# A change to a kernel

A Trainium2 kernel in Tile for eight cores. Each change is traced through the code before it is run; then its result is given, and at the end why.

## The inputs

From the reference program:

~~~python
D_MODEL = 1024
BATCH = 1
SEQ = 1024
DEPTH = 1
D_MIX = D_MODEL
CONV_CH = D_MIX // 2
CONV_GROUPS = 8
N_HEADS = 8
HEAD_DIM = 64
ATT_CH = N_HEADS * HEAD_DIM
CONV_WIDTH = 31
GRID_W = 64
MAX_KH = 8
KW = 16
EPS = 1e-6
PROJ_OUT = 3 * CONV_CH + 4 * ATT_CH
kernel_name = "hybrid_conformer_conv_natten_block"
_first_inputs = setup_float32
_narrow_inputs = setup_float32
_drawn_inputs = setup_float32
def setup_float32(seed: int = 0) -> dict:
    key = jax.random.key(0)
    ks = jax.random.split(key, 16)
    f32 = jnp.float32
    nrm = lambda k, s: jax.random.normal(k, s, f32)
    return {
        "x": nrm(ks[0], (BATCH, SEQ, D_MODEL)),
        "ln_g": 1.0 + 0.01 * nrm(ks[1], (DEPTH, D_MODEL)),
        "w_in": nrm(ks[2], (DEPTH, D_MODEL, PROJ_OUT)) * D_MODEL ** -0.5,
        "b_in": 0.01 * nrm(ks[3], (DEPTH, PROJ_OUT)),
        "dw_w": nrm(ks[4], (DEPTH, CONV_WIDTH, CONV_CH)) * CONV_WIDTH ** -0.5,
        "dw_b": 0.01 * nrm(ks[5], (DEPTH, CONV_CH)),
        "cln_g": 1.0 + 0.01 * nrm(ks[6], (DEPTH, CONV_CH)),
        "cln_b": 0.01 * nrm(ks[7], (DEPTH, CONV_CH)),
        "pw_w": nrm(ks[8], (DEPTH, CONV_CH, CONV_CH)) * CONV_CH ** -0.5,
        "pw_b": 0.01 * nrm(ks[9], (DEPTH, CONV_CH)),
        "rpb": 0.02 * nrm(ks[10], (DEPTH, N_HEADS, 2 * MAX_KH - 1, 2 * KW - 1)),
        "gn_conv_g": 1.0 + 0.01 * nrm(ks[11], (DEPTH, CONV_CH)),
        "gn_att_g": 1.0 + 0.01 * nrm(ks[12], (DEPTH, ATT_CH)),
        "w_out": nrm(ks[13], (DEPTH, D_MIX, D_MODEL)) * D_MIX ** -0.5,
        "final_g": 1.0 + 0.01 * nrm(ks[14], (D_MODEL,)),
    }
def setup_float32(seed=0):
    import zlib
    import numpy as np
    out = dict(_first_inputs(seed))
    spreads = {}
    factors = {'ln_g': 5.827,
     'dw_b': 29.293,
     'cln_g': 62.635,
     'cln_b': 64.0,
     'pw_b': 45.797,
     'rpb': 8.0,
     'gn_conv_g': 62.548,
     'gn_att_g': 64.0,
     'final_g': 33.043,
     'b_in': 6.355}
    for name, (base, spread) in spreads.items():
        noise = np.random.default_rng([zlib.crc32(name.encode()), seed]).standard_normal(out[name].shape)
        drawn = base * np.exp(spread * noise) if base else spread * noise
        out[name] = __import__('jax').numpy.asarray(drawn.astype(out[name].dtype))
    for name, factor in factors.items():
        out[name] = (out[name] * factor).astype(out[name].dtype)
    return out
def setup_float32(seed=0):
    out = dict(_narrow_inputs(seed))
    wider = {'cln_g': 8.97,
     'cln_b': 9.09,
     'pw_b': 8.93,
     'gn_conv_g': 8.89,
     'gn_att_g': 9.11,
     'final_g': 6.47}
    for name, times in wider.items():
        mean = out[name].mean()
        out[name] = (mean + times * (out[name] - mean)).astype(out[name].dtype)
    return out
def setup_float32(seed=0):
    import zlib
    import numpy as np
    out = dict(_drawn_inputs(seed))
    spreads = {}
    factors = {}
    for name, (base, spread) in spreads.items():
        noise = np.random.default_rng([zlib.crc32(name.encode()), seed]).standard_normal(out[name].shape)
        drawn = base * np.exp(spread * noise) if base else spread * noise
        out[name] = __import__('jax').numpy.asarray(drawn.astype(out[name].dtype))
    for name, factor in factors.items():
        out[name] = (out[name] * factor).astype(out[name].dtype)
    return out
def setup_inputs():
    return {k: jnp.asarray(v).astype(jnp.bfloat16) for k, v in setup_float32(0).items()}
~~~

## The kernel

This version passes the check below.

~~~python
from concourse import mybir, bass
from concourse.replica_groups import logical_to_physical_core_id, get_dma_mask_from_physical
AF = mybir.ActivationFunctionType
ALU = mybir.AluOpType
BF = mybir.dt.bfloat16
F32 = mybir.dt.float32
EPS = 1e-6
EIGHT = ("core_a", "core_b", "hbm")
MASK = 30000.0
ORDER = """
qk10 tanh vev qk00 ld6 th1 vbc u2 qk11 prep qk01 cv0 qk02 cv1 qk12 qk03 qk13 kev0 cv2 kev1
qev0 cv3 qev1 s10 cv4 m10 s11 e10 cv5 m11 s02 e11 cv6 m02 s01 e02 cv7 m01 s00 uA
t02 m00 t11 pA02 uD s03 s12 e00 m03 z10 pA11 usend m12 t00 e03 z11 pD00 e12 mu z12
cent e01 t12 z13 cent2 pD12 vr zc1 z00 lv vt rv zea1 cn z01 vpA vg zg1 z02 zeb1
v_ vpB vc z03 zec1 t10 ea zc0 zs1 t01 a00 eb s13 pD01 t03 m13 zea0 a01 pD03 a02
e13 pD10 zg0 a03 zeb0 a10 t13 sq0 pwb pD13 ox1 zec0 ms0 a11 ec zs0 a12 lr0 ac a13
pw rr0 oz0 zsend sq1 yt0 ms1 oz1 y2 ys0 ox0 lr1 gs yz oa0 lg rg rr1 yc0 oc0
yc1 yt1 ys1 oc1 fj0 fp0 oa1 fr0 mine0 fj1 gat0 fp1 fr1 mine1 gat1
"""
def input_shard_spec():
    return {
        "x": (None, EIGHT, None),
        "dw_w": (None, None, EIGHT),
        "dw_b": (None, EIGHT),
        "gn_att_g": (None, EIGHT),
        "gn_conv_g": (None, EIGHT),
        "rpb": (None, EIGHT, None, None),
    }
def kernel(tc, ins, outs):
    nc = tc.nc
    out = outs[0]
    with tc.sbuf_pool(name="sbuf", bufs=1) as sb, tc.psum_pool(name="ps", bufs=8) as pp:
        _body(tc, nc, ins, out, sb, pp)
def _body(tc, nc, ins, out, sb, pp):
    V, S, G, T = nc.vector, nc.scalar, nc.gpsimd, nc.tensor
    cnt = [0]
    def psf():
        cnt[0] += 1
        return pp.tile([128, 512], F32, name=f"ps{cnt[0]}", tag="ps")
    def psb():
        cnt[0] += 1
        return pp.tile([128, 1024], BF, name=f"ps{cnt[0]}", tag="ps")
    def st(shape, dt, name):
        return sb.tile(shape, dt, name=name)
    def ts(out, in0, s1, s2, op0, op1=None, eng=V):
        if op1 is None:
            eng.tensor_scalar(out=out, in0=in0, scalar1=s1, scalar2=None, op0=op0)
        else:
            eng.tensor_scalar(out=out, in0=in0, scalar1=s1, scalar2=s2, op0=op0, op1=op1)
    def tt(out, in0, in1, op, eng=V):
        eng.tensor_tensor(out=out, in0=in0, in1=in1, op=op)
    hn = [st([128, 2, 8, 128], BF, f"hn{i}") for i in range(4)]
    hm = [st([128, 2, 128], BF, f"hm{i}") for i in range(4)]
    uR = st([128, 4, 128], BF, "uR")
    zR = st([128, 4, 128], BF, "zR")
    yA = [st([128, 4, 64], BF, f"yA{w}") for w in range(2)]
    ev = [st([128, 8, 512], BF, f"ev{w}") for w in range(2)]
    mine = [e[:, 0] for e in ev]
    with tc.manual_schedule(), tc.collective(replica_groups=[list(range(8))],
                                             shared_outs=[t[:] for t in hn + [uR, zR] + yA + ev], sems=18) as cc:
        xs = st([128, 1024], BF, "xs")
        nc.sync.dma_start(out=xs[:, 0:512], in_=ins["x"][0, :, 0:512])
        nc.scalar.dma_start(out=xs[:, 512:1024], in_=ins["x"][0, :, 512:1024])
        S.preload_act_table_set("natural_log_exp_and_others")
        rp = st([15, 31], BF, "rp")
        NROW = 48
        prow = st([NROW, 128], BF, "prow")
        lrow = st([8, 128], BF, "lrow")
        V.memset(prow[:], 0.0)
        nc.sync.dma_start(out=rp[:], in_=ins["rpb"][0, 0])
        nc.sync.dma_start(out=lrow[:], in_=ins["ln_g"][0].rearrange("(k p) -> k p", p=128))
        pid = nc.sync.partition_id()
        csl = bass.ds(pid * 64, 64)
        wv = ins["w_in"][0].rearrange("(k p) (b c) -> p k b c", p=128, b=7)
        wqkv = st([128, 8, 192], BF, "wqkv")
        wab = st([128, 8, 128], BF, "wab")
        wz = st([128, 8, 128], BF, "wz")
        pid2 = nc.scalar.partition_id()
        csl2 = bass.ds(pid2 * 64, 64)
        nc.scalar.dma_start(out=wab[:, :, 64:128], in_=wv[:, :, 1, csl2])
        nc.scalar.dma_start(out=wab[:, :, 0:64], in_=wv[:, :, 0, csl2])
        E = nc.dram_tensor("rpb_pad", [16, 80], BF)
        gf0 = st([128, 960], BF, "gf0")
        rpp = st([16, 80], BF, "rpp")
        V.memset(rpp[:], MASK)
        warm = st([128, 512], BF, "warm")
        V.memset(warm[:], 0.0)
        def heat(n):
            wp = psf()
            for _ in range(n):
                T.matmul(wp[:], warm[:, 0:128], warm[:], start=True, stop=True)
        heat(9)
        ident = st([128, 128], BF, "ident")
        G.memset(ident[:], 1.0)
        G.affine_select(out=ident[:], in_=ident[:], pattern=[[-1, 128]], compare_op=ALU.is_equal, fill=0.0, base=0, channel_multiplier=1)
        flip = st([128, 4, 32], BF, "flip")
        G.memset(flip[:], 1.0)
        G.affine_select(out=flip[:], in_=flip[:], pattern=[[32, 4], [1, 32]], compare_op=ALU.is_equal, fill=0.0, base=-127, channel_multiplier=1)
        di = st([128, 48], mybir.dt.int32, "di")
        for p in range(4):
            G.iota(di[32 * p:32 * p + 32, :], pattern=[[1, 48]], base=-8, channel_multiplier=-1)
        eps = st([128, 1], F32, "eps")
        V.memset(eps[:], EPS)
        u2 = st([128, 528], BF, "u2")
        V.memset(u2[:, 0:8], 0.0)
        V.memset(u2[:, 520:528], 0.0)
        m2 = st([128, 128], BF, "m2")
        V.memset(m2[0:64, :], 1.0 / 64)
        V.memset(m2[64:128, :], EPS / 64)
        ones512 = st([128, 128], BF, "ones512")
        V.memset(ones512[:], 1.0 / 512)
        rm = st([128, 12], BF, "rm")
        V.memset(rm[:], MASK)
        for p in range(4):
            V.memset(rm[32 * p:32 * p + 32, p:p + 8], 0.0)
        vp = st([128, 10, 128], BF, "vp")
        V.memset(vp[:, :, 64:128], 1.0)
        junk = st([128, 512], F32, "junk")
        junk2 = st([128, 512], BF, "junk2")
        ssa = st([128, 1], F32, "ssa")
        ssb = st([128, 1], F32, "ssb")
        V.tensor_tensor_reduce(out=junk2[:], in0=xs[:, 0:512], in1=xs[:, 0:512], scale=1.0, scalar=0.0, op0=ALU.mult, op1=ALU.add, accum_out=ssb[:])
        nc.sync.dma_start(out=wqkv[:, :, 128:192], in_=wv[:, :, 5, csl])
        ts(rpp[0:15, 24:55], rp[:], -1.0, None, ALU.mult)
        nc.sync.dma_start(out=E[:, :], in_=rpp[:])
        nc.sync.dma_start(out=gf0[:], in_=bass.AP(E[:, :].tensor, 0, [[80, 4], [1, 32], [1, 960]]))
        nc.sync.dma_start(out=prow[0:7, 0:64], in_=ins["b_in"][0].rearrange("(b c) -> b c", b=7)[:, csl])
        nc.sync.dma_start(out=prow[12:43, 0:64], in_=ins["dw_w"][0])
        for i, nm in enumerate(("dw_b", "gn_att_g", "gn_conv_g")):
            nc.sync.dma_start(out=prow[7 + i:8 + i, 0:64], in_=ins[nm][0:1])
        ss = st([128, 1], F32, "ss")
        rstd = st([128, 1], F32, "rstd")
        S.activation(junk[:], xs[:, 512:1024], AF.Square, accum_out=ssa[:])
        lps = psb()
        T.transpose(lps[:, 0:8], lrow[:], ident[0:8, 0:8])
        lng = st([128, 8], F32, "lng")
        tt(ss[:], ssa[:], ssb[:], ALU.add)
        S.activation(rstd[:], ss[:], AF.Ln, bias=eps[:], scale=1.0 / 1024)
        S.activation(rstd[:], rstd[:], AF.Exp, scale=-0.5)
        dhi = st([128, 128], BF, "dhi")
        dlo = st([128, 128], BF, "dlo")
        ts(dhi[:], ident[:], rstd[:], None, ALU.mult)
        V.scalar_tensor_tensor(out=dlo[:], in0=ident[:], scalar=rstd[:], in1=dhi[:], op0=ALU.mult, op1=ALU.subtract)
        V.tensor_copy(lng[:], lps[:, 0:8])
        for half in range(2):
            ps = psf()
            for kk in range(4):
                k = half * 4 + kk
                for n_, d_ in enumerate((dhi, dlo)):
                    T.matmul(ps[:, 128 * kk:128 * kk + 128], xs[:, 128 * k:128 * k + 128], d_[:], start=(n_ == 0), stop=(n_ == 1))
            if half == 1:
                heat(10)
            for i in range(2):
                pi = half * 2 + i
                tt(hm[pi][:], ps[:, 256 * i:256 * i + 256].rearrange("p (k t) -> p k t", k=2),
                   lng[:, 2 * pi:2 * pi + 2].unsqueeze(2).to_broadcast([128, 2, 128]), ALU.mult)
                inc = cc.remote_dma_broadcast_einops(hn[pi][:], hm[pi][:], remote_sem=cc.sems[pi], repeat="R p k t -> S p k R t")
                cc.wait_inc(cc.sems[pi], inc, acquire=[hn[pi][:]])
        gate = st([1, 2], BF, "gate")
        nc.sync.dma_start(out=gate[:], in_=hm[3][0:1, 0, 0:2])
        for b in range(2):
            nc.sync.dma_start(out=wqkv[:, :, 64 * b:64 * b + 64], in_=wv[:, :, 3 + b, csl])
        nc.sync.dma_start(out=wz[:, :, 0:64], in_=wv[:, :, 6, csl])
        nc.sync.dma_start(out=wz[:, :, 64:128], in_=wv[:, :, 2, csl])
        pw = st([128, 4, 512], BF, "pw")
        nc.sync.dma_start(out=pw[:], in_=ins["pw_w"][0].rearrange("(p j) n -> p j n", j=4))
        cgb = st([128, 12], BF, "cgb")
        for i, nm in enumerate(("cln_g", "cln_b")):
            nc.sync.dma_start(out=cgb[:, 4 * i:4 * i + 4], in_=ins[nm][0].rearrange("(p j) -> p j", j=4))
        pbr = st([1, 512], BF, "pbr")
        nc.sync.dma_start(out=pbr[:], in_=ins["pw_b"][0:1])
        ones1 = st([1, 128], BF, "ones1")
        G.memset(ones1[:], 1.0)
        wo = [st([128, 4, 1024], BF, f"wo{i}") for i in range(2)]
        for i in range(2):
            nc.sync.dma_start(out=wo[i][:], in_=ins["w_out"][0, 512 * i:512 * i + 512].rearrange("(p j) n -> p j n", j=4))
        gf = st([128, 512], BF, "gf")
        for h in range(2):
            nc.sync.dma_start(out=gf[64 * h:64 * h + 64, :], in_=ins["final_g"][512 * h:512 * h + 512].partition_broadcast(64))
        id2 = st([128, 64], BF, "id2")
        tt(id2[:], ident[:, 0:64], ident[:, 64:128], ALU.add)
        V.tensor_copy(prow[:, 64:128], prow[:, 0:64])
        pps = psb()
        T.transpose(pps[:, 0:NROW], prow[:], ident[0:NROW, 0:NROW])
        pc = st([128, NROW], F32, "pc")
        V.tensor_copy(pc[:], pps[:, 0:NROW])
        wq = st([128, 17, 2], BF, "wq")
        for s in range(2):
            sl = slice(64 * s, 64 * s + 64)
            for o in range(2):
                c0 = 12 - o - s
                ts(wq[sl, :, o], pc[sl, c0:c0 + 34].rearrange("p (m o) -> p m o", o=2)[:, :, 0], 0.5, None, ALU.mult)
        cw = st([128, 34, 64], BF, "cw")
        tt(cw[:], id2[:].unsqueeze(1).to_broadcast([128, 34, 64]),
           wq[:].rearrange("p m o -> p (m o)").unsqueeze(2).to_broadcast([128, 34, 64]), ALU.mult, eng=G)
        bz = st([128, 3], F32, "bz")
        for (o, col, gcol) in ((0, 6, 8), (64, 2, 9)):
            sl = slice(o, o + 64)
            V.tensor_copy(bz[sl, 0:1], pc[sl, col:col + 1])
            V.tensor_copy(bz[sl, 1:2], pc[sl, gcol:gcol + 1])
        hbb = st([128, 1], F32, "hbb")
        ts(hbb[:], pc[:, 1:2], 0.5, None, ALU.mult)
        dt_ = st([128, 48], F32, "dt_")
        V.tensor_copy(dt_[:], di[:])
        cm = [st([128, 48], BF, f"cm{w}") for w in range(2)]
        for w in range(2):
            o1 = (ALU.is_lt, -8.5) if w == 0 else (ALU.is_gt, 7.5)
            o2 = (ALU.is_gt, 7.5) if w == 0 else (ALU.is_lt, -8.5)
            esl = slice(24, 48) if w == 0 else slice(0, 24)
            tmp = st([128, 24], BF, f"cmt{w}")
            ts(cm[w][:], dt_[:], o1[1], MASK, o1[0], ALU.mult)
            ts(tmp[:], dt_[:, esl], o2[1], MASK, o2[0], ALU.mult)
            tt(cm[w][:, esl], cm[w][:, esl], tmp[:], ALU.add)
        NK = [384, 512, 512, 384]
        OFF = [0, 384, 896, 1408]
        TOFF = [0, 384, 896, 1408]
        D0 = [4, 0, 0, 0]
        DN = [8, 12, 12, 8]
        BP = [0, 0, 4, 0]
        tb = [st([128, 1792], BF, f"tb{w}") for w in range(2)]
        for w in range(2):
            for j in range(4):
                b0 = OFF[j] + DN[j] * 32
                lo, hi = (0, BP[j]) if BP[j] else (DN[j], 16)
                V.memset(tb[w][:, b0 + 8 * lo:b0 + 8 * hi], MASK)
        idp = st([128, 128], BF, "idp")
        V.tensor_copy(idp[:].rearrange("p (w r c) -> p r w c", w=2, c=32), ident[:].rearrange("p (r w c) -> p r w c", w=2, c=32))
        pair = st([128, 128], F32, "pair")
        V.tensor_copy(pair[:, 0:64], id2[:])
        V.tensor_copy(pair[:, 64:128], id2[:])
        bd = st([128, 8, 16], BF, "bd")
        V.memset(bd[:], 1.0 / 64)
        G.affine_select(out=bd[:], in_=bd[:], pattern=[[-16, 8], [0, 16]], compare_op=ALU.is_ge, fill=0.0, base=0, channel_multiplier=1)
        G.affine_select(out=bd[:], in_=bd[:], pattern=[[16, 8], [0, 16]], compare_op=ALU.is_ge, fill=0.0, base=15, channel_multiplier=-1)
        gt = st([128, 12, 48], BF, "gt")
        gr = st([128, 12, 48], BF, "gr")
        def table_flip():
            for i in range(2):
                gps = psf()
                T.matmul(gps[:, 0:288], flip[:].rearrange("p a b -> p (a b)"), gf0[:].rearrange("p (d e) -> p d e", e=80)[:, 6 * i:6 * i + 6, 0:48], start=True, stop=True)
                S.copy(gt[:, 6 * i:6 * i + 6].rearrange("p d e -> p (d e)"), gps[:, 0:288])
            tt(gr[:], gt[:], rm[:].unsqueeze(2).to_broadcast([128, 12, 48]), ALU.add)
        def table(w):
            be = 40 if w == 0 else 0
            for j in range(4):
                src = gr if j in (1, 2) else gt
                n = DN[j]
                d = slice(D0[j], D0[j] + n)
                nA = n * 32
                tt(tb[w][:, OFF[j]:OFF[j] + nA].rearrange("p (r c) -> p r c", c=32), src[:, d, 8:40],
                   cm[w][:, 8:40].unsqueeze(1).to_broadcast([128, n, 32]), ALU.add)
                bo = OFF[j] + nA + 8 * BP[j]
                tt(tb[w][:, bo:bo + 8 * n].rearrange("p (r c) -> p r c", c=8), src[:, d, be:be + 8],
                   cm[w][:, be:be + 8].unsqueeze(1).to_broadcast([128, n, 8]), ALU.add)
        S.preload_act_table_set("exp_and_others")
        pv = psf()
        pab = [psf(), psf()]
        pwp = st([128, 4, 4, 128], BF, "pwp")
        H = [slice(0, 512), slice(512, 1024)]
        def hk(k):
            return hn[k // 2][:, k % 2].rearrange("p r t -> p (r t)")
        for k in range(8):
            if k == 3:
                table_flip()
                table(0)
                table(1)
            ho = hk(k).rearrange("p (n o) -> p o n", o=2)
            for b in (1, 0):
                for s_ in range(2):
                    T.matmul(pab[b][64 * s_:64 * s_ + 64, :], wab[:, k, 64 * b:64 * b + 64], ho[:, 1 - s_], start=(k == 0), stop=(k == 7))
            for hf in range(2):
                T.matmul(pv[64 * hf:64 * hf + 64, :], wqkv[:, k, 128:192], hk(k)[:, H[hf]], start=(k == 0), stop=(k == 7))
        th = st([128, 512], BF, "th")
        qT = st([64, 1024], BF, "qT")
        kT = st([64, 1024], BF, "kT")
        vs = st([128, 512], BF, "vs")
        vb = st([128, 2, 8, 8], BF, "vb")
        ops = {}
        pq = {}
        def op_(name):
            def deco(f):
                ops[name] = f
                return f
            return deco
        @op_("tanh")
        def _():
            S.activation(th[:], pab[1][:], AF.Tanh, bias=hbb[:], scale=0.5)
        @op_("ld6")
        def _():
            S.preload_act_table_set("natural_log_exp_and_others")
        @op_("th1")
        def _():
            ts(th[:], th[:], 1.0, None, ALU.add)
        @op_("u2")
        def _():
            V.scalar_tensor_tensor(out=u2[:, 8:520], in0=pab[0][:], scalar=pc[:, 0:1], in1=th[:], op0=ALU.add, op1=ALU.mult)
        def qk(hf, c):
            if c == 0:
                pq[hf] = psf()
            for k in (2 * c, 2 * c + 1):
                T.matmul(pq[hf][:], wqkv[:, k, 0:128], hk(k)[:, H[hf]], start=(k == 0), stop=(k == 7))
        def kev(hf):
            S.activation(kT[:, H[hf]], pq[hf][64:128, :], AF.Identity, bias=pc[64:128, 4:5])
        def qev(hf):
            ts(qT[:].rearrange("p (w r c) -> p r w c", w=2, c=32)[:, 8 * hf:8 * hf + 8],
               pq[hf][0:64, :].rearrange("p (r w c) -> p r w c", w=2, c=32), pc[0:64, 3:4], -0.125, ALU.add, ALU.mult)
        for hf in range(2):
            for c in range(4):
                ops[f"qk{hf}{c}"] = lambda hf=hf, c=c: qk(hf, c)
            ops[f"kev{hf}"] = lambda hf=hf: kev(hf)
            ops[f"qev{hf}"] = lambda hf=hf: qev(hf)
        @op_("vev")
        def _():
            ts(vs[:].rearrange("p (w r c) -> p r w c", w=2, c=32), pv[:].rearrange("p (r w c) -> p r w c", w=2, c=32),
               pc[:, 5:6], None, ALU.add)
        @op_("vbc")
        def _():
            vsv = vs[:].rearrange("p (w r c) -> p w r c", w=2, c=32)
            G.tensor_copy(vb[:, 0], vsv[:, 1, :, 0:8])
            G.tensor_copy(vb[:, 1], vsv[:, 0, :, 24:32])
        pvt = [None]
        @op_("vt")
        def _():
            pvt[0] = psb()
            for w in range(2):
                for rb in range(2):
                    i = 2 * w + rb
                    T.transpose(pvt[0][:, 128 * i:128 * i + 128], vs[:, 256 * w + 128 * rb:256 * w + 128 * rb + 128], ident[:])
            for w in range(2):
                for hf in range(2):
                    T.transpose(pvt[0][64 * hf:64 * hf + 64, 512 + 64 * w:576 + 64 * w], vb[64 * hf:64 * hf + 64, w].rearrange("p r c -> p (r c)"),
                                ident[64 * hf:64 * hf + 64, 64 * hf:64 * hf + 64])
        @op_("vpA")
        def _():
            for w in range(2):
                S.copy(vp[:, 5 * w:5 * w + 4, 0:64].rearrange("p (h r) c -> p r h c", h=2),
                       pvt[0][:, 256 * w:256 * w + 256].rearrange("p (r h c) -> p r h c", r=2, h=2))
        @op_("vpB")
        def _():
            V.tensor_copy(vp[:].rearrange("p (w k) c -> p w k c", w=2)[:, :, 4, 0:64], pvt[0][:, 512:640].rearrange("p (w c) -> p w c", w=2))
        kv = kT[:].rearrange("p (r c) -> p r c", c=64)
        A0 = [0, 0, 1, 2]
        NA = [2, 3, 3, 2]
        pj = {}
        pts = {}
        av = {}
        sp = {}
        BR = [(0, 8), (0, 16), (0, 16), (8, 16)]
        sbt = {}
        def s_mm(w, j):
            bc = 32 if w == 0 else 24
            na, a0 = NA[j], A0[j]
            b0, b1 = BR[j]
            s_ps = sp[w, j] = psf()
            lq = qT[:, 512 * w + 128 * j:512 * w + 128 * j + 128]
            T.matmul(s_ps[:, 0:128 * na], lq, kv[:, 4 * a0:4 * (a0 + na), 32 * w:32 * w + 32], start=True, stop=True)
            T.matmul(s_ps[:, 128 * na:128 * na + 8 * (b1 - b0)], lq, kv[:, b0:b1, bc:bc + 8], start=True, stop=True)
        def smx(w, j):
            off = TOFF[j]
            m = 128 * NA[j] + 8 * (BR[j][1] - BR[j][0])
            sbj = sbt[w, j] = st([128, m], F32, f"s{w}{j}")
            mx = sbt[w, j, 1] = st([128, 1], F32, f"mx{w}{j}")
            V.tensor_tensor_reduce(out=sbj[:], in0=sp[w, j][:, 0:m], in1=tb[w][:, off:off + m], scale=1.0, scalar=3.0e38,
                                   op0=ALU.add, op1=ALU.min, accum_out=mx[:])
        def sexp(w, j):
            m = 128 * NA[j] + 8 * (BR[j][1] - BR[j][0])
            p_ = pj[w, j] = st([128, m], BF, f"p{w}{j}")
            S.activation(p_[:], sbt[w, j][:], AF.Exp, bias=sbt[w, j, 1][:], scale=-1.0)
        def ptr(w, j):
            na = NA[j]
            n = 128 * na
            b0, b1 = BR[j]
            ptp = psb()
            for c in range(na):
                T.transpose(ptp[:, 128 * c:128 * c + 128], pj[w, j][:, 128 * c:128 * c + 128], ident[:])
            T.transpose(ptp[8 * b0:8 * b1, n:n + 128], pj[w, j][:, n:n + 8 * (b1 - b0)], ident[:])
            pts[w, j] = ptp
        def pte(w, j, eng):
            na = NA[j]
            n = 128 * na
            b0, b1 = BR[j]
            ptp = pts[w, j]
            pt = pts[w, j] = st([128, n + 128], BF, f"pt{w}{j}")
            cp = V.tensor_copy if eng == "D" else S.copy
            if b1 - b0 < 16:
                cp(pt[:, 0:n], ptp[:, 0:n])
                cp(pt[8 * b0:8 * b1, n:n + 128], ptp[8 * b0:8 * b1, n:n + 128])
            else:
                cp(pt[:], ptp[:, 0:n + 128])
        def av_(w, j):
            na, a0 = NA[j], A0[j]
            if w not in av:
                av[w] = psf()
            pt = pts[w, j]
            for c in range(na + 1):
                ch = 5 * w + (a0 + c if c < na else 4)
                kk = slice(8 * BR[j][0], 8 * BR[j][1]) if c == na else slice(0, 128)
                T.matmul(av[w][:, 128 * j:128 * j + 128], vp[kk, ch, :], pt[kk, 128 * c:128 * c + 128], start=(c == 0), stop=(c == na))
        for w in range(2):
            for j in range(4):
                ops[f"s{w}{j}"] = lambda w=w, j=j: s_mm(w, j)
                ops[f"m{w}{j}"] = lambda w=w, j=j: smx(w, j)
                ops[f"e{w}{j}"] = lambda w=w, j=j: sexp(w, j)
                ops[f"t{w}{j}"] = lambda w=w, j=j: ptr(w, j)
                ops[f"pD{w}{j}"] = lambda w=w, j=j: pte(w, j, "D")
                ops[f"pA{w}{j}"] = lambda w=w, j=j: pte(w, j, "A")
                ops[f"a{w}{j}"] = lambda w=w, j=j: av_(w, j)
        an = {}
        def sq_(w):
            an[w, "sq"] = st([128, 512], BF, f"sq{w}")
            S.activation(an[w, "sq"][:], av[w][:], AF.Square)
        def ms_(w):
            an[w] = psf()
            T.matmul(an[w][:], m2[:], an[w, "sq"][:], start=True, stop=True)
        def lr_(w):
            an[w, "lr"] = st([64, 512], F32, f"lr{w}")
            S.activation(an[w, "lr"][:], an[w][0:64, :], AF.Ln)
        def rr_(w):
            an[w, "rr"] = st([64, 512], BF, f"rr{w}")
            S.activation(an[w, "rr"][:], an[w, "lr"][:], AF.Exp, scale=-0.5)
        def oz_(w):
            an[w, "oz"] = st([64, 512], BF, f"oz{w}")
            tt(an[w, "oz"][:].rearrange("p (r c) -> p r c", c=32), av[w][0:64, :].rearrange("p (r c) -> p r c", c=32),
               zs[0:64, :].rearrange("p (r c) -> p r c", c=64)[:, :, 32 * w:32 * w + 32], ALU.mult)
        def yt_(w):
            an[w, "y"] = st([64, 512], BF, f"yT{w}")
            tt(an[w, "y"][:], an[w, "oz"][:], an[w, "rr"][:], ALU.mult)
        def ysend(w):
            inc = cc.remote_dma_broadcast_einops(yA[w][:], an[w, "y"][:].rearrange("p (s f) -> p s f", s=8), remote_sem=cc.sems[6 + w],
                                                 rearrange="R (p j) S f -> S (R p) j f", sizes={"j": 4})
            cc.wait_inc(cc.sems[6 + w], inc, acquire=[yA[w][:]])
        for nm, f in (("sq", sq_), ("ms", ms_), ("lr", lr_), ("rr", rr_), ("oz", oz_), ("yt", yt_), ("ys", ysend)):
            for w in range(2):
                ops[f"{nm}{w}"] = lambda f=f, w=w: f(w)
        zc = st([128, 1024], BF, "zc")
        ze = st([128, 1024], F32, "ze")
        zt = st([128, 1024], BF, "zt")
        zs = st([128, 1024], BF, "zs")
        zp = {}
        def z_mm(hf, c):
            if c == 0:
                zp[hf] = psf()
            for k in (2 * c, 2 * c + 1):
                T.matmul(zp[hf][:], wz[:, k, :], hk(k)[:, H[hf]], start=(k == 0), stop=(k == 7))
        def zc_(hf):
            ts(zc[:, H[hf]], zp[hf][:], bz[:, 0:1], -40.0, ALU.add, ALU.max)
        def ze1(hf):
            S.activation(ze[:, H[hf]], zc[:, H[hf]], AF.Exp, scale=-1.0)
        def ze2(hf):
            S.activation(ze[:, H[hf]], ze[:, H[hf]], AF.Ln, bias=1.0)
        def ze3(hf):
            S.activation(zt[:, H[hf]], ze[:, H[hf]], AF.Exp, scale=-1.0)
        def zg_(hf):
            ts(zc[:, H[hf]], zc[:, H[hf]], bz[:, 1:2], None, ALU.mult, eng=G)
        def zs_(hf):
            tt(zs[:, H[hf]], zc[:, H[hf]], zt[:, H[hf]], ALU.mult, eng=G)
        for nm, f in (("zc", zc_), ("zea", ze1), ("zeb", ze2), ("zec", ze3), ("zg", zg_), ("zs", zs_)):
            for hf in range(2):
                ops[f"{nm}{hf}"] = lambda f=f, hf=hf: f(hf)
        for hf in range(2):
            for c in range(4):
                ops[f"z{hf}{c}"] = lambda hf=hf, c=c: z_mm(hf, c)
        @op_("zsend")
        def z_send():
            inc = cc.remote_dma_broadcast_einops(zR[:], zs[64:128, :].rearrange("p (s f) -> p s f", s=8), remote_sem=cc.sems[4],
                                                 rearrange="R (p j) S f -> S (R p) j f", sizes={"j": 4})
            cc.wait_inc(cc.sems[4], inc, acquire=[zR[:]])
        gx = st([128, 4, 128], BF, "gx")
        bx = st([128, 4, 128], BF, "bx")
        @op_("prep")
        def pool_prep():
            for j in range(4):
                G.tensor_copy(pwp[:, j], pw[:, j].rearrange("p (q o) -> p o q", o=4))
            G.tensor_copy(gx[:], cgb[:, 0:4].unsqueeze(2).to_broadcast([128, 4, 128]))
            G.tensor_copy(bx[:], cgb[:, 4:8].unsqueeze(2).to_broadcast([128, 4, 128]))
        cvp = []
        def conv(lo, hi):
            if lo == 0:
                cvp.append(psf())
            for m in range(lo, hi):
                T.matmul(cvp[0][:], cw[:, 2 * m:2 * m + 2, :].rearrange("p o c -> p (o c)"), u2[:, m:m + 512], start=(m == 0), stop=(m == 16))
        uT = st([64, 1024], BF, "uT")
        uTv = uT[:].rearrange("p (n o) -> p n o", o=2)
        for c in range(8):
            ops[f"cv{c}"] = lambda c=c: conv(2 * c, 2 * c + 2 if c < 7 else 17)
        @op_("uA")
        def _():
            S.activation(uTv[:, :, 0], cvp[0][0:64, :], AF.Identity, bias=pc[0:64, 7:8])
        @op_("uD")
        def _():
            ts(uTv[:, :, 1], cvp[0][64:128, :], pc[64:128, 7:8], None, ALU.add)
        @op_("usend")
        def _():
            inc = cc.remote_dma_broadcast_einops(uR[:], uT[:].rearrange("p (s f) -> p s f", s=8), remote_sem=cc.sems[5],
                                                 rearrange="R (p j) S f -> S (R p) j f", sizes={"j": 4})
            cc.wait_inc(cc.sems[5], inc, acquire=[uR[:]])
        yc = st([128, 4, 2, 64], BF, "ycT")
        ct = {}
        def t4(name, dt=BF):
            ct[name] = st([128, 4, 128], dt, name)
            return ct[name]
        def bc4(ap):
            return ap.unsqueeze(1).to_broadcast([128, 4, 128])
        def a4(name, out, in_, func, **kw):
            ops[name] = lambda: S.activation(out(), in_(), func, **kw)
        @op_("mu")
        def _():
            mu = ct["mu"] = psf()
            for j in range(4):
                T.matmul(mu[:, 0:128], ones512[:], uR[:, j, :], start=(j == 0), stop=(j == 3))
        ops["cent"] = lambda: tt(t4("cent")[:], uR[:], bc4(ct["mu"][:, 0:128]), ALU.subtract)
        ops["cent2"] = lambda: tt(t4("cent2")[:], ct["cent"][:], ct["cent"][:], ALU.mult)
        @op_("vr")
        def _():
            vr = ct["vr"] = psf()
            for j in range(4):
                T.matmul(vr[:, 0:128], ones512[:], ct["cent2"][:, j, :], start=(j == 0), stop=(j == 3))
        lv = st([128, 128], F32, "lv")
        rv = st([128, 128], BF, "rv")
        ops["lv"] = lambda: S.activation(lv[:], ct["vr"][:, 0:128], AF.Ln, bias=eps[:])
        ops["rv"] = lambda: S.activation(rv[:], lv[:], AF.Exp, scale=-0.5)
        ops["cn"] = lambda: tt(t4("cn")[:], ct["cent"][:], bc4(rv[:]), ALU.mult)
        ops["vg"] = lambda: tt(t4("vg")[:], ct["cn"][:], gx[:], ALU.mult)
        ops["v_"] = lambda: tt(t4("v_")[:], ct["vg"][:], bx[:], ALU.add)
        ops["vc"] = lambda: ts(t4("vc")[:], ct["v_"][:], -40.0, None, ALU.max)
        ops["ea"] = lambda: S.activation(t4("e_", F32)[:], ct["vc"][:], AF.Exp, scale=-1.0)
        ops["eb"] = lambda: S.activation(ct["e_"][:], ct["e_"][:], AF.Ln, bias=1.0)
        ops["ec"] = lambda: S.activation(t4("sg")[:], ct["e_"][:], AF.Exp, scale=-1.0)
        ops["ac"] = lambda: tt(t4("ac")[:], ct["v_"][:], ct["sg"][:], ALU.mult)
        @op_("pwb")
        def _():
            pws = ct["pws"] = psf()
            for jo in range(4):
                T.matmul(pws[:, 128 * jo:128 * jo + 128], pbr[0:1, :].rearrange("q (p j) -> q j p", j=4)[:, jo], ones1[:], start=(jo == 0), stop=False,
                         skip_group_check=True)
        @op_("pw")
        def _():
            pws = ct["pws"]
            for jo in range(4):
                for j in range(4):
                    T.matmul(pws[:, 128 * jo:128 * jo + 128], pwp[:, j, jo, :], ct["ac"][:, j, :], start=False, stop=(j == 3), skip_group_check=True)
        def pv4():
            return ct["pws"][:].rearrange("p (j t) -> p j t", j=4)
        ops["y2"] = lambda: S.activation(t4("y2")[:], pv4(), AF.Square)
        ops["yz"] = lambda: tt(t4("yz")[:], pv4(), zR[:], ALU.mult)
        @op_("gs")
        def _():
            gs = ct["gs"] = psf()
            for j in range(4):
                T.matmul(gs[:, 0:128], bd[:].rearrange("p a b -> p (a b)"), ct["y2"][:, j, :], start=(j == 0), stop=(j == 3))
        lg = st([128, 128], F32, "lg")
        rg = st([128, 128], BF, "rg")
        ops["lg"] = lambda: S.activation(lg[:], ct["gs"][:, 0:128], AF.Ln, bias=eps[:])
        ops["rg"] = lambda: S.activation(rg[:], lg[:], AF.Exp, scale=-0.5)
        def yc_(w):
            rgv = rg[:].rearrange("p (r w c) -> p w r c", r=2, w=2)
            tt(yc[:, :, w].rearrange("p j (r c) -> p j r c", r=2), ct["yz"][:].rearrange("p j (r w c) -> p w j r c", r=2, w=2)[:, w],
               rgv[:, w].unsqueeze(1).to_broadcast([128, 4, 2, 32]), ALU.mult)
        ops["yc0"] = lambda: yc_(0)
        ops["yc1"] = lambda: yc_(1)
        op = {}
        def out_x(w):
            o = op[w] = psf()
            for h in range(2):
                T.matmul(o[64 * h:64 * h + 64, :], idp[:, 64 * w:64 * w + 64], xs[:, 512 * h:512 * h + 512], start=True, stop=False)
        def out_conv(w, stop=False):
            o = op[w]
            for j in range(4):
                for h in range(2):
                    T.matmul(o[64 * h:64 * h + 64, :], yc[:, j, w, :], wo[0][:, j, 512 * h:512 * h + 512], start=False, stop=stop and j == 3)
        def out_att(w, stop=False):
            o = op[w]
            for j in range(4):
                for h in range(2):
                    T.matmul(o[64 * h:64 * h + 64, :], yA[w][:, j, :], wo[1][:, j, 512 * h:512 * h + 512], start=False, stop=stop and j == 3)
        fin = {}
        def fj_(w):
            fin[w] = st([128, 1], F32, f"fs{w}")
            fj = st([128, 512], BF, f"fj{w}")
            S.activation(fj[:], op[w][:], AF.Square, accum_out=fin[w][:])
        def fp_(w):
            fin[w, "p"] = psf()
            T.matmul(fin[w, "p"][:, 0:1], pair[:], fin[w][:], start=True, stop=True)
        def fr_(w):
            fr = fin[w, "r"] = st([128, 1], F32, f"fr{w}")
            S.activation(fr[:], fin[w, "p"][:, 0:1], AF.Ln, bias=eps[:], scale=1.0 / 1024)
            S.activation(fr[:], fr[:], AF.Exp, scale=-0.5)
        def mine_(w):
            V.scalar_tensor_tensor(out=mine[w], in0=op[w][:], scalar=fin[w, "r"][:], in1=gf[:], op0=ALU.mult, op1=ALU.mult)
        def gather(w):
            ov = out[0].rearrange("(R r w c) (h n) -> w h r c R n", R=8, r=2, w=2, h=2)
            q = [slice(32 * i, 32 * i + 32) for i in range(4)]
            near, far = cc.sems[8 + 5 * w], cc.sems[9 + 5 * w:13 + 5 * w]
            for arm in tc.SwitchCoreId([mybir.EngineType.Pool, mybir.EngineType.SP], n=128):
                r = arm.logical % 8
                root = arm.logical - r
                pa = logical_to_physical_core_id(root)
                if r != 0:
                    mask = get_dma_mask_from_physical(logical_to_physical_core_id(arm.logical), pa)
                    for i in range(4 if r > 3 else 1):
                        ps_ = q[i] if r > 3 else slice(0, 128)
                        cc.remote_dma(ev[w][ps_, r], ev[w][ps_, 0], remote_sem=far[i] if r > 3 else near, pid=pa % 8, routing_id=arm.pa.rid,
                                      dma_engine_mask=mask)
                else:
                    cc.wait_inc(near, 3 * 16, acquire=[ev[w][:, 1:4]])
                    for i in range(4):
                        cc.wait_inc(far[i], 4 * 8, acquire=[ev[w][q[i], 4:8]])
                    for i in range(4):
                        nc.sync.dma_start(out=ov[w, i // 2, i % 2][:, 0:4, :], in_=ev[w][q[i], 0:4, :])
                    for i in range(4):
                        nc.sync.dma_start(out=ov[w, i // 2, i % 2][:, 4:8, :], in_=ev[w][q[i], 4:8, :])
        LAST = {}
        for w in range(2):
            ops[f"ox{w}"] = lambda w=w: out_x(w)
            ops[f"oc{w}"] = lambda w=w: out_conv(w, LAST[w] == "oc")
            ops[f"oa{w}"] = lambda w=w: out_att(w, LAST[w] == "oa")
            ops[f"fj{w}"] = lambda w=w: fj_(w)
            ops[f"fp{w}"] = lambda w=w: fp_(w)
            ops[f"fr{w}"] = lambda w=w: fr_(w)
            ops[f"mine{w}"] = lambda w=w: mine_(w)
            ops[f"gat{w}"] = lambda w=w: gather(w)
        order = ORDER.split()
        for w in range(2):
            LAST[w] = "oc" if order.index(f"oc{w}") > order.index(f"oa{w}") else "oa"
        for nm in order:
            ops[nm]()
~~~

## The check

Each version is built for the chip and then run in the instruction-level simulator with its race detector on. The run must end, and the outputs must be finite and agree with the reference within bounds. A version can fail by a data race, a semaphore race, a deadlock, NaN or inf, wrong values, a read of memory that it has not written, or a refusal by the build. The simulator fills memory that was never written with NaN and refuses most reads of bytes that still belong to an earlier tile. Tile gives a tile its slot at its first write; tiles of one tag take their slots in the order in which the code first writes them, while other ready work may be reordered; a deadlock over slots is found when the kernel is built.

## Change 1, to the kernel above

~~~diff
--- before.py
+++ after.py
@@ -8,14 +8,14 @@
 EIGHT = ("core_a", "core_b", "hbm")
 MASK = 30000.0
 ORDER = """
-qk10 tanh vev qk00 ld6 th1 vbc u2 qk11 prep qk01 cv0 qk02 cv1 qk12 qk03 qk13 kev0 cv2 kev1
-qev0 cv3 qev1 s10 cv4 m10 s11 e10 cv5 m11 s02 e11 cv6 m02 s01 e02 cv7 m01 s00 uA
-t02 m00 t11 pA02 uD s03 s12 e00 m03 z10 pA11 usend m12 t00 e03 z11 pD00 e12 mu z12
-cent e01 t12 z13 cent2 pD12 vr zc1 z00 lv vt rv zea1 cn z01 vpA vg zg1 z02 zeb1
-v_ vpB vc z03 zec1 t10 ea zc0 zs1 t01 a00 eb s13 pD01 t03 m13 zea0 a01 pD03 a02
-e13 pD10 zg0 a03 zeb0 a10 t13 sq0 pwb pD13 ox1 zec0 ms0 a11 ec zs0 a12 lr0 ac a13
-pw rr0 oz0 zsend sq1 yt0 ms1 oz1 y2 ys0 ox0 lr1 gs yz oa0 lg rg rr1 yc0 oc0
-yc1 yt1 ys1 oc1 fj0 fp0 oa1 fr0 mine0 fj1 gat0 fp1 fr1 mine1 gat1
+qk10 tanh vev flip ld6 th1 qk11 vbc u2 prep qk00 cv0 gt qk01 gr cv1 qk02 tb1 cv2 qk03
+tb0 qk12 kev0 cv3 qk13 qev0 cv4 kev1 s00 cv5 qev1 cv6 m00 s11 e00 cv7 m11 s03 uA t00
+m03 s13 e11 s12 uD s01 e03 m13 s02 usend pA00 m12 t03 s10 e13 z10 m02 e12 mu m10
+e02 t13 cent z11 pA13 t02 cent2 z12 e10 pD02 pA03 vr m01 z13 lv vt rv zc1 e01 z00
+cn vpA t01 vg z01 zea1 vpB v_ z02 zeb1 zg1 vc pD01 ea z03 zec1 a00 zc0 t12 eb
+t11 zs1 a01 pD12 zea0 pD11 a02 zeb0 zg0 a03 t10 ox0 sq0 pD10 pwb zec0 a10 ms0 ec a11
+zs0 a12 lr0 ac a13 pw rr0 oz0 zsend sq1 yt0 ms1 oz1 y2 ys0 ox1 lr1 gs yz oa0
+lg rg rr1 yc0 oc0 yc1 yt1 ys1 oc1 fj0 fp0 oa1 fr0 mine0 fj1 gat0 fp1 fr1 mine1 gat1
 """
 def input_shard_spec():
     return {
@@ -69,6 +69,7 @@
         V.memset(prow[:], 0.0)
         nc.sync.dma_start(out=rp[:], in_=ins["rpb"][0, 0])
         nc.sync.dma_start(out=lrow[:], in_=ins["ln_g"][0].rearrange("(k p) -> k p", p=128))
+        nc.sync.dma_start(out=prow[12:43, 0:64], in_=ins["dw_w"][0])
         pid = nc.sync.partition_id()
         csl = bass.ds(pid * 64, 64)
         wv = ins["w_in"][0].rearrange("(k p) (b c) -> p k b c", p=128, b=7)
@@ -123,9 +124,7 @@
         nc.sync.dma_start(out=wqkv[:, :, 128:192], in_=wv[:, :, 5, csl])
         ts(rpp[0:15, 24:55], rp[:], -1.0, None, ALU.mult)
         nc.sync.dma_start(out=E[:, :], in_=rpp[:])
-        nc.sync.dma_start(out=gf0[:], in_=bass.AP(E[:, :].tensor, 0, [[80, 4], [1, 32], [1, 960]]))
         nc.sync.dma_start(out=prow[0:7, 0:64], in_=ins["b_in"][0].rearrange("(b c) -> b c", b=7)[:, csl])
-        nc.sync.dma_start(out=prow[12:43, 0:64], in_=ins["dw_w"][0])
         for i, nm in enumerate(("dw_b", "gn_att_g", "gn_conv_g")):
             nc.sync.dma_start(out=prow[7 + i:8 + i, 0:64], in_=ins[nm][0:1])
         ss = st([128, 1], F32, "ss")
@@ -160,6 +159,7 @@
         nc.sync.dma_start(out=gate[:], in_=hm[3][0:1, 0, 0:2])
         for b in range(2):
             nc.sync.dma_start(out=wqkv[:, :, 64 * b:64 * b + 64], in_=wv[:, :, 3 + b, csl])
+        nc.sync.dma_start(out=gf0[:], in_=bass.AP(E[:, :].tensor, 0, [[80, 4], [1, 32], [1, 960]]))
         nc.sync.dma_start(out=wz[:, :, 0:64], in_=wv[:, :, 6, csl])
         nc.sync.dma_start(out=wz[:, :, 64:128], in_=wv[:, :, 2, csl])
         pw = st([128, 4, 512], BF, "pw")
@@ -234,11 +234,15 @@
         G.affine_select(out=bd[:], in_=bd[:], pattern=[[16, 8], [0, 16]], compare_op=ALU.is_ge, fill=0.0, base=15, channel_multiplier=-1)
         gt = st([128, 12, 48], BF, "gt")
         gr = st([128, 12, 48], BF, "gr")
+        gps = []
         def table_flip():
             for i in range(2):
-                gps = psf()
-                T.matmul(gps[:, 0:288], flip[:].rearrange("p a b -> p (a b)"), gf0[:].rearrange("p (d e) -> p d e", e=80)[:, 6 * i:6 * i + 6, 0:48], start=True, stop=True)
-                S.copy(gt[:, 6 * i:6 * i + 6].rearrange("p d e -> p (d e)"), gps[:, 0:288])
+                gps.append(psf())
+                T.matmul(gps[i][:, 0:288], flip[:].rearrange("p a b -> p (a b)"), gf0[:].rearrange("p (d e) -> p d e", e=80)[:, 6 * i:6 * i + 6, 0:48], start=True, stop=True)
+        def table_gt():
+            for i in range(2):
+                S.copy(gt[:, 6 * i:6 * i + 6].rearrange("p d e -> p (d e)"), gps[i][:, 0:288])
+        def table_gr():
             tt(gr[:], gt[:], rm[:].unsqueeze(2).to_broadcast([128, 12, 48]), ALU.add)
         def table(w):
             be = 40 if w == 0 else 0
@@ -260,10 +264,6 @@
         def hk(k):
             return hn[k // 2][:, k % 2].rearrange("p r t -> p (r t)")
         for k in range(8):
-            if k == 3:
-                table_flip()
-                table(0)
-                table(1)
             ho = hk(k).rearrange("p (n o) -> p o n", o=2)
             for b in (1, 0):
                 for s_ in range(2):
@@ -275,7 +275,7 @@
         kT = st([64, 1024], BF, "kT")
         vs = st([128, 512], BF, "vs")
         vb = st([128, 2, 8, 8], BF, "vb")
-        ops = {}
+        ops = {"flip": table_flip, "gt": table_gt, "gr": table_gr, "tb0": lambda: table(0), "tb1": lambda: table(1)}
         pq = {}
         def op_(name):
             def deco(f):
@@ -604,10 +604,9 @@
                 else:
                     cc.wait_inc(near, 3 * 16, acquire=[ev[w][:, 1:4]])
                     for i in range(4):
-                        cc.wait_inc(far[i], 4 * 8, acquire=[ev[w][q[i], 4:8]])
-                    for i in range(4):
                         nc.sync.dma_start(out=ov[w, i // 2, i % 2][:, 0:4, :], in_=ev[w][q[i], 0:4, :])
                     for i in range(4):
+                        cc.wait_inc(far[i], 4 * 8, acquire=[ev[w][q[i], 4:8]])
                         nc.sync.dma_start(out=ov[w, i // 2, i % 2][:, 4:8, :], in_=ev[w][q[i], 4:8, :])
         LAST = {}
         for w in range(2):
~~~

### Trace

**1. Hunks in order.**
- `ORDER`: new sequence with new names `flip`, `gt`, `gr`, `tb0`, `tb1`. It permutes the s/m/e/t/p/z ops, swaps `ox0` and `ox1`, and moves some evacuations between engines (`pA00`, `pA03`, `pA13`, `pD11`, `pD02`). It touches the eight `ps` slots and the PE, ACT, DVE and Pool queues.
- The `dw_w` DMA into `prow[12:43, 0:64]` moves up, to just after `lrow`.
- The `gf0` DMA moves from just after the `E` write to after `gate` and the two `wqkv` loads.
- `table_flip` is split into flip, `table_gt` and `table_gr`; the PSUM tiles are kept in list `gps`.
- The calls at `k == 3` are removed, and `ops` is seeded with the five new names.
- `gather`: the `far[i]` waits now sit one by one before each second-half store.

**2. The `prow` move.** Is the memset still first? `V.memset(prow[:], 0.0)` is traced before the `rp` load, and the moved DMA comes after `lrow`. The write-after-write on `prow` therefore runs memset, then DMA. Later DMAs fill rows 0:7 and 7 to 9, disjoint from 12:43. The moved line uses neither `pid` nor `csl`. Both readers, `V.tensor_copy(prow[:, 64:128], prow[:, 0:64])` and the transpose, remain behind it.

**3. The `gf0` move.** It reads DRAM `E`, written by `nc.sync.dma_start(out=E[:, :], in_=rpp[:])`. The Trainium skill's DMA page says that two DMAs on one queue are not ordered, so the edge must be a completion wait. The source AP is built on `E[:, :].tensor`, the same handle, so a tracked read-after-write remains, and the write is still traced first. The highest index is 3·80 + 31 + 959 = 1230, below 1280.

Can the new place block for ever? `gate` before it waits for `hm[3]`, which needs `xs`, `dhi`, `dlo` and `lng`, none of which needs `gf0`. The first reader of `gf0` is now `flip`, traced much later. No cycle.

**4. The split table.** Each name needs a writer before its reader: `flip` (writes `gps[0]`, `gps[1]`), `gt` (reads both, writes both halves of `gt`), `gr` (reads `gt`, `rm`), `tb1`, `tb0`. The order has flip, gt, gr, tb1, tb0, and the first `m` is `m00` after all of them. `table_flip` runs once, so `gps[i]` has indices 0 and 1. `S.copy` in `gt` runs after `ld6`; the skill's ScalarE page puts copy in every set. `tanh` still precedes `ld6`, under `exp_and_others`. Tail memsets of `tb` are traced before the loop and cover other columns than `table` writes.

**5. PSUM slots, eight of tag `ps`.** The earlier tiles have their last readers before the ops. Could the ninth live tile wait on a reader traced later? Live sets:
- Start: pv, pab0, pab1 = 3. `qk10` makes 4; `tanh` and `vev` leave pab0, pq1; `flip` makes 4; `u2` leaves 3; `qk00` and `cv0` make 5; `gt` drops to pq1, pq0, cvp.
- `qev0`: pq1, cvp. `s00` 3, `qev1` 2, `m00` 1, `s11` 2, `m11` 1, `s03` 2, `t00` 3, `m03` 2, `s13` 3, `s12` 4, `uD` 3, `s01` 4, `m13` 3, `s02` 4.
- `pA00` 3, `m12` 2, `t03` 3, `s10` 4, `z10` 5, `m02` 4, `mu` 5, `m10` 4, `t13` 5, `cent` 4, `pA13` 3, `t02` 4, `pD02` and `pA03` leave s01, zp1; `vr` 3, `m01` 2, `lv` 1.
- `vt` 2, `zc1` 1, `z00` 2, `t01` 3, `vpB` 2, `pD01` 1, `a00` 2, `zc0` 1, `t12` and `t11` 3, down to av0 after `pD11`.
- `t10`, `ox0` 3; `pD10` 2; `pwb`, `a10`, `ms0` 5; `lr0` 4; `oz0` 3; `ms1` 4; `oz1` 3; `ox1` 4; `lr1` 3; `gs` 4; `yz` and `lg` leave op0, op1.

The peak is 5, so no slot wait looks forward.

**6. Attention data order.** `s00` needs query rows 0 to 3 and `kv` rows 0 to 7, plus border rows 0:8: `qev0` and `kev0` are both earlier, and so is `qk03`. `s11` reads key rows 0 to 11, and `kev1` comes before. `s03` needs rows 12 to 15 of q: `qev1` is earlier. Every pair m→e→t→p→a was walked: e.g. `m01 … e01 … t01 … pD01 … a01`, `m10 … e10 … t10 … pD10 … a10`, `pA13` well before `a13`. `vpA` and `vpB` precede `a00`.

Do the moved evacuations read unset bytes? For j = 0 and 3 both variants take the branch `if b1 - b0 < 16`, copying only partitions 8·b0 to 8·b1 of the border block, and there `av_` reads the same `kk`. ScalarE and VectorE may both read bf16 PSUM.

**7. Gate, conv and norm chains.** `zg_` overwrites `zc` in place: `zea1` is before `zg1`, and `zea0` before `zg0`, so the exponent sees unscaled data. `zc1` follows `z13`, `zc0` follows `z03`; `zs1` follows `zec1` and `zg1`, `zs0` follows `zec0`; `zsend` and `oz0` follow both. `cw` and `u2` precede `cv0`; `uA` and `uD` follow `cv7`, which reaches m = 16; `usend` follows both, and `mu` follows the acquire of `uR`. Each core sends before its own `mu`, and no sender needs a peer's `uR` first. `prep` precedes `vg`, `v_` and `pw`.

**8. Accumulation.** `LAST[0]` stays `oc`, and `LAST[1]` stays `oa`; each `ox` starts its own `op` tile before `oc` and `oa`. `pwb` starts its bank once, and `pw` adds without start. The `av` groups for j = 0 to 3 each end before the next start, so clearing bits loses no open sum.

**9. `gather`.** The root waits `near` at 3·16 = 48, then stores slots 0:4 of all four quadrants; slot 0 is its own `mine`. Slots 1:4 carry the acquire. Then i = 0: `far[0]` at 4·8 = 32, store `ev[w][q[0], 4:8]`; i = 3 likewise. Is any 4:8 store ahead of its wait? The acquire names exactly the bytes of the following store. The early stores read columns 0 to 2047, the far writes land in 2048 to 4095: disjoint, so no race with senders. Counts and semaphores are unchanged, and senders wait on no root store. Which engine carries `wait_inc` is not printed; if it is Pool, its waits depend on no SP store except at most an earlier finished read.

**10. Weighing.** No ordering fault, slot cycle, stale read or illegal operand was found. The riskiest new accesses are the first-half stores issued ahead of the `far` waits, closed by `cc.wait_inc(near, 3 * 16, acquire=[ev[w][:, 1:4]])`, and the later `gf0` read, closed by the shared `E` tensor. A pass is forecast, with residual doubt over wait handling inside the switch arm.

Verdict before the run: it passes the check (chance of passing: 86 in 100).

### Result

The version failed with a data race.

~~~text
concourse.bass_interp.WorkerRaceCondition: Worker process crashed during simulation: 1 (exit code 1), 2 (exit code 1), 3 (exit code 1), 4 (exit code 1), 5 (exit code 1), 6 (exit code 1), 7 (exit code 1), 8 (exit code 1)
Worker 1 raised bass_rust.PsumBankConflict: PSUM bank conflict (core 0): PE WRITE(ps33_637) and the earlier PE WRITE(ps33_637) both use PSUM bank 0, partitions 0-31, and nothing orders them: the earlier instruction is PE instruction #376 and engine PE is only synchronized with PE instructions through #358. PSUM collision: two Tensor Engine matmuls from different row tiles (stationary operands at SBUF partitions 0 and 64, tiling mode 64x128) write the same PSUM bank quadrant (partitions 0-127 and 0-127) without ordering. The PE array runs different row tiles of one tiling mode concurrently; on  [cut]
Prior Instruction I-640 :  PE Matmult out=[dt.float32@ps33_637_set:[[512, 128], [1, 128]]] in=[dt.bfloat16@pt00_520_set+256:[[384, 64], [1, 128]], dt.bfloat16@vp_181_set+512:[[1280, 64], [1, 128]]] start_tensor_calc=False stop_tensor_calc=True tile_size=(64, 128) tile_position=(0, 0) ldweights=False  layer=timed_kernel
Current Instruction I-671 :  PE Matmult out=[dt.float32@ps33_637_set+384:[[512, 128], [1, 128]]] in=[dt.bfloat16@pt03_577_set+24832:[[384, 64], [1, 128]], dt.bfloat16@vp_181_set+82432:[[1280, 64], [1, 128]]] start_tensor_calc=False stop_tensor_calc=True tile_size=(64, 128) tile_position=(64, 0) ldweights=False  update:S[PE_88]+=11 layer=timed_kernel
Prior Instruction Traceback:
File "kernel.py", line 33, in kernel
_body(tc, nc, ins, out, sb, pp)
File "kernel.py", line 625, in _body
ops[nm]()
File "kernel.py", line 407, in <lambda>
ops[f"a{w}{j}"] = lambda w=w, j=j: av_(w, j)
~~~

## Trying a fix

The message sets I-640, the last matmul of `a00` (rows 0:64 of `vp`, #376), against I-671, that of `a03` (rows 64:128). Both write bank 0, partitions 0-127, and PE is synchronized only through #358. The message is cut after "on". Before change 1, `t03` followed `a00`, so `a03` waited for `pD03`, hence for a later PE instruction. The new `ORDER` puts `t03` and `pA03` before `a00`; `a01` and `a02` also wait only for earlier transposes. `a10` and `a13` have the same slip: `t13` now comes early. A repair must supply a round trip through another engine between each pair. `t12` follows `a00`, so placing `a12` before `a03` waits for `pD12`. Placing `a13` before `t10` makes `a10` wait through `pD10`. This keeps the early transposes and evacuations.

~~~diff
--- before.py
+++ after.py
@@ -14,6 +14,6 @@
 e02 t13 cent z11 pA13 t02 cent2 z12 e10 pD02 pA03 vr m01 z13 lv vt rv zc1 e01 z00
 cn vpA t01 vg z01 zea1 vpB v_ z02 zeb1 zg1 vc pD01 ea z03 zec1 a00 zc0 t12 eb
-t11 zs1 a01 pD12 zea0 pD11 a02 zeb0 zg0 a03 t10 ox0 sq0 pD10 pwb zec0 a10 ms0 ec a11
-zs0 a12 lr0 ac a13 pw rr0 oz0 zsend sq1 yt0 ms1 oz1 y2 ys0 ox1 lr1 gs yz oa0
+t11 zs1 a01 pD12 zea0 pD11 a02 zeb0 zg0 a12 a03 a13 t10 ox0 sq0 pD10 pwb zec0 a10 ms0 ec a11
+zs0 lr0 ac pw rr0 oz0 zsend sq1 yt0 ms1 oz1 y2 ys0 ox1 lr1 gs yz oa0
 lg rg rr1 yc0 oc0 yc1 yt1 ys1 oc1 fj0 fp0 oa1 fr0 mine0 fj1 gat0 fp1 fr1 mine1 gat1
 """
~~~

Both pairs gain a chain: `a00`, `t12`, `pD12`, `a12`, `a03`, and `a13`, `t10`, `pD10`, `a10`. The `av` groups still close one by one, in disjoint columns, before `sq0` and `sq1`. Opening `av[1]` earlier leaves at most five live PSUM tiles of eight. `pD12` and `pA13` precede their new readers. The remaining doubt is a second fault hidden behind this one, such as in `gather`. Chance of passing: 88 in 100.

The patched version passed the check.

The run confirms that the pair in the message is now ordered. It does not test the `a10`/`a13` move alone, and the patched version was not run on a chip. The patch cures the fault by moving matmuls around waits that PE already had: `a03` now comes after `a12`'s wait for `pD12`, and `a13` now comes before the `t10` that `a10` waits for through `pD10`. It gives up some freedom: `a03` now stands behind `pD12`, and the `av[1]` bank is held from an earlier point. The try's "must supply a round trip" is too strong: writing `a00` and `a03`, and likewise `a10` and `a13`, into separate PSUM tiles would also keep the two row tiles out of one bank. That repair was not run.

## Why change 1 failed

The Trainium skill's PSUM page gives the rule: different row tiles may not write one PSUM bank at the same time, and software must order them. Before the change `pD03`, and for the second pair `pD13`, supplied that order.

The page measures collisions between overlapping row tiles. Here full-height matmuls lie between, and it also says that matmuls complete in program order, so harm on a chip is unclear.

The trace in hindsight. Step 8 stopped short, though its sentence holds for the has-written bits: "The `av` groups for j = 0 to 3 each end before the next start, so clearing bits loses no open sum." It assumed that PE queue order settles everything else in one bank. Step 6 had the evidence, "`av_` reads the same `kk`", but checked only for unset bytes. Putting `BR` through `kk` gives 0:64 and 64:128, and comparing the places of `t03` and `a00` in the two `ORDER` strings shows the lost wait. Step 10's "No ordering fault" falls with it, and so does its choice of the riskiest accesses.

Step 6 also understates `s11`: its border reads `kv` rows 0 to 15, not only 0 to 11; `kev1` is still earlier. Step 9 left open a Pool wait: by default `wait_inc` executes nothing and binds later accesses to the acquired buffers. Step 5's peak of 5 stands, and the patched version keeps it.

To carry over. When a reorder moves matmuls of one tiling mode whose stationary operands start at different partitions (here 0 and 64) but which write one PSUM bank quadrant, find the cross-engine wait that ordered them and check that the new order keeps or replaces it, or give each row tile its own PSUM tile; PE queue order alone does not satisfy the checker.
